# A change to a kernel

A Trainium2 kernel in Tile. Each change is traced through the code before it is run; then its result is given, and at the end why.

## The inputs

From the reference program:

~~~python
D_MODEL = 1024
BATCH = 1
SEQ = 512
DEPTH = 4
CTX_LEN = 256
GRID_W = 64
N_MIXERS = 3
N_CONV_LAYERS = (DEPTH + 2) // N_MIXERS
N_RWKV_LAYERS = (DEPTH + 1) // N_MIXERS
N_ATTN_LAYERS = DEPTH // N_MIXERS
CONV_WIDTH = 31
RWKV_HEAD = 64
RWKV_HEADS = D_MODEL // RWKV_HEAD
DECAY_LORA = 64
ICLR_LORA = 64
ATTN_HEAD = 128
ATTN_Q_HEADS = D_MODEL // 64
ATTN_KV_HEADS = ATTN_Q_HEADS // 2
ATTN_GROUP = ATTN_Q_HEADS // ATTN_KV_HEADS
ATTN_QW = ATTN_Q_HEADS * ATTN_HEAD
ATTN_KVW = ATTN_KV_HEADS * ATTN_HEAD
Q_BLOCK = 128
ROPE_THETA = 10000.0
AXIS_DIM = ATTN_HEAD // 2
NORM_EPS = 1e-6
LN_EPS = 1e-5
GN_EPS = 64e-5
kernel_name = "hybrid_conv_rwkv7_gqa_prefix_dit"
~~~

The reference program's inputs, by name, type and shape:

~~~text
x: float32 [1, 512, 1024]
c: float32 [1, 1024]
ctx: float32 [1, 256, 1024]
c_ctx: float32 [1024]
norm_g: float32 [4, 1024]
mod_w: float32 [4, 1024, 3072]
mod_b: float32 [4, 3072]
conv_w_in: float32 [2, 1024, 3072]
conv_dw: float32 [2, 31, 1024]
conv_db: float32 [2, 1024]
conv_ln_g: float32 [2, 1024]
conv_ln_b: float32 [2, 1024]
conv_w_out: float32 [2, 1024, 1024]
rwkv_mu: float32 [1, 6, 1024]
rwkv_w_r: float32 [1, 1024, 1024]
rwkv_w_k: float32 [1, 1024, 1024]
rwkv_w_v: float32 [1, 1024, 1024]
rwkv_w_g: float32 [1, 1024, 1024]
rwkv_w0: float32 [1, 2, 1024]
rwkv_w1: float32 [1, 2, 1024, 64]
rwkv_w2: float32 [1, 2, 64, 1024]
rwkv_a0: float32 [1, 2, 1024]
rwkv_a1: float32 [1, 2, 1024, 64]
rwkv_a2: float32 [1, 2, 64, 1024]
rwkv_k_k: float32 [1, 1024]
rwkv_k_a: float32 [1, 1024]
rwkv_r_k: float32 [1, 16, 64]
rwkv_ln_g: float32 [1, 1024]
rwkv_ln_b: float32 [1, 1024]
rwkv_w_o: float32 [1, 1024, 1024]
attn_w_in: float32 [1, 1024, 6144]
attn_q_g: float32 [1, 128]
attn_k_g: float32 [1, 128]
attn_w_out: float32 [1, 2048, 1024]
final_g: float32 [1024]
~~~

## The kernel

This version passes the check below. Parts that the changes do not touch are left out, as marked.

~~~python
from contextlib import ExitStack
import numpy as np
import concourse.bass as bass
import concourse.tile as tile
from concourse import mybir
F32 = mybir.dt.float32
F32R = mybir.dt.float32r
AF = mybir.ActivationFunctionType
ALU = mybir.AluOpType
AX = mybir.AxisListType
PSUM = bass.MemoryType.PSUM
DRAM = bass.MemoryType.DRAM
D = 1024
P = 128
NT = D // P
CTX = 256
SEQ = 512
TOK = CTX + SEQ
CW = 31
PAD = CW // 2
DEPTH = 4
C_ID, C_ONE, C_BLK, C_TRI, C_MASK, C_END = 0, 128, 256, 384, 512, 640
def shape_constants():
# ... lines 24 to 30 left out
    c[:, C_MASK:C_MASK + P] = np.tile(m, (2, 1))
# ... lines 32 to 41 left out
class Trunk:
    def __init__(self, tc, I, out, upto=DEPTH, dumps=None):
        self.tc, self.nc, self.I, self.out = tc, tc.nc, I, out
        self.upto, self.dumps = upto, dumps or {}
    marks = None
    def mark(self, label):
        if self.marks is not None:
            self.marks.append((int(self.nc.get_next_instruction_name()[2:]), label))
    def vec(self, name, n=1):
        b = self.vbase[name]
        return self.VT[:, b:b + NT * n]
    def load_vectors(self, ctx):
        nc, tc, I = self.nc, self.tc, self.I
        rows = []
        def add(name, ap, n):
            rows.append((name, ap, n * NT))
# ... lines 58 to 74 left out
        self.VT = self.cp.tile([P, nt * P], F32, name="VT")
        self.vbase = {}
        with tc.tile_pool(name="vr", bufs=1) as vp, tc.tile_pool(name="vps", bufs=2, space=PSUM) as vps:
            VR = vp.tile([P, nt, P], F32, name="VR")
# ... lines 79 to 89 left out
            for t in range(nt):
                ps = vps.tile([P, P], F32, name="vps")
                nc.tensor.transpose(ps, VR[:, t, :], self.ident)
                nc.vector.tensor_copy(self.VT[:, t * P:(t + 1) * P], ps)
    def wload(self, src, kt, cols, lo_eng):
        nc = self.nc
        n = kt * cols
        raw = self.wp.tile([P, 1024], F32, tag="wraw", name="wraw")
        nc.sync.dma_start(raw[:, :n].rearrange("p (k c) -> p k c", c=cols),
                          src.rearrange("(k p) c -> p k c", p=P))
        hi = self.wp.tile([P, 1024], F32R, tag="whi", name="whi")
        nc.scalar.activation(hi[:, :n], raw[:, :n], AF.Copy)
        lo = self.wp.tile([P, 1024], F32R, tag="wlo", name="wlo")
        lo_eng.tensor_tensor(out=lo[:, :n], in0=raw[:, :n], in1=hi.bitcast(F32)[:, :n], op=ALU.subtract)
        return (hi[:, :n].rearrange("p (k c) -> p k c", c=cols),
                lo[:, :n].rearrange("p (k c) -> p k c", c=cols))
    def mm3(self, segs, w, x, kt, m0=0, m=P, k0=0, first=True, last=True):
        nc = self.nc
        (wh, wl), (xh, xl) = w, x
        for k in range(kt):
            for i, (a, b) in enumerate(((wh, xh), (wh, xl), (wl, xh))):
                for ps, ts in segs:
                    nc.tensor.matmul(ps, a[:, k, m0:m0 + m], b[k0 + k][:, ts],
                                     start=first and k == 0 and i == 0,
                                     stop=last and k == kt - 1 and i == 2)
    def modulation(self, i):
# ... lines 116 to 118 left out
        for n in range(6):
            ps = self.ps_s.tile([P, 512], F32, tag="sm", name="mps")
            for h in range(2):
                raw = self.mp.tile([P, 4, 512], F32, tag="mraw", name="mraw")
# ... lines 123 to 128 left out
            row = self.mp.tile([2, 512], F32, tag="mrow", name="mrow")
            nc.vector.tensor_copy(row, ps[0:2, :])
            pt = self.ps_s.tile([P, 512], F32, tag="sm", name="mpt")
# ... lines 132 to 142 left out
    def shift_c(self, i, m, s):
        return self.modT[i][:, m, s:s + 1]
    def gate_c(self, i, m, s):
        return self.modT[i][:, 16 + m, s:s + 1]
    def stat_begin(self, lat_only=False):
        self.stat_ps = self.ps_b.tile([P, 1024], F32, tag="big", name="stat")
        self.stat_segs = [(0, CTX, SEQ)] if lat_only else [(0, CTX, SEQ), (512, 0, CTX)]
    def stat_add(self, m):
        nc = self.nc
        sq = self.tp.tile([P, TOK], F32, tag="sq", name="sq")
        for o, t0, n in self.stat_segs:
            nc.scalar.activation(sq[:, t0:t0 + n], self.xs(m, o // 512), AF.Square)
            nc.tensor.matmul(self.stat_ps[:, o:o + n], self.mean_m, sq[:, t0:t0 + n],
                             start=(m == 0), stop=(m == NT - 1))
    def stat_end(self):
        nc = self.nc
        self.rpool = ExitStack()
        rp = self.rpool.enter_context(self.tc.tile_pool(name="rp", bufs=1, side="right"))
        self.R = R = rp.tile([P, TOK], F32, tag="R", name="R", bufs=1)
        for o, t0, n in self.stat_segs:
            nc.scalar.activation(R[:, t0:t0 + n], self.stat_ps[:, o:o + n], AF.Sqrt, bias=self.eps_n)
            nc.vector.reciprocal(R[:, t0:t0 + n], R[:, t0:t0 + n])
    def segs_of(self, lat_only):
        return [(0, CTX, SEQ)] if lat_only else [(0, CTX, SEQ), (1, 0, CTX)]
    def normed(self, i, R, lat_only):
        nc = self.nc
        out = []
        for m in range(NT):
            hh, hl = self.hhi[:, m, :], self.hlo[:, m, :]
            t = self.tp.tile([P, TOK], F32, tag="t", name="t")
# ... lines 173 to 179 left out
    def conv_layer(self, i, j, lat_only, filler):
        nc, tc, I = self.nc, self.tc, self.I
# ... lines 182 to 195 left out
        with tc.tile_pool(name="cv", bufs=1) as cv, tc.tile_pool(name="cd", bufs=1, space=DRAM) as cd:
            SGD = [cd.tile([P, TOK], F32, name=f"SGD{m}", tag=f"SGD{m}") for m in range(NT)]
            Y = [cv.tile([P, nout], F32, name=f"Y{m}", tag=f"Y{m}") for m in range(NT)]
            hx = self.hx
            for m in range(NT):
                pss = []
                for part in (1, 0, 2):
                    w = self.wload(w_in[:, part * D + m * P: part * D + (m + 1) * P], NT, P, nc.gpsimd)
                    ps = self.ps_b.tile([P, 1024], F32, tag="big", name="cps")
# ... lines 205 to 208 left out
                th = cv.tile([P, 1024], F32, tag="th", name="th")
                nn = 512 + (0 if lat_only else CTX)
                nc.scalar.activation(th[:, :nn], pb[:, :nn], AF.Tanh, scale=0.5)
                yp = cv.tile([P, width], F32, tag="yp", name="yp", bufs=2)
# ... lines 213 to 219 left out
                sg = cv.tile([P, TOK], F32, tag="sg", name="sg", bufs=2)
# ... lines 221 to 227 left out
                a2 = cv.tile([P, nout], F32, tag="a2", name="a2")
                for q in range(npool):
# ... lines 230 to 233 left out
                    else:
                        a3 = cv.tile([P, nout], F32, tag="a3", name="a3")
# ... lines 236 to 245 left out
            pm = self.ps_b.tile([P, 1024], F32, tag="big", name="pm")
            pq = self.ps_b.tile([P, 1024], F32, tag="big", name="pq")
            for m in range(NT):
                sq = self.tp.tile([P, 783], F32, tag="sq", name="sqy")
# ... lines 250 to 258 left out
            mean = cv.tile([P, TOK], F32, tag="a2", name="mean")
            rs = cv.tile([P, TOK], F32, tag="a3", name="rs")
            m2 = self.tp.tile([P, TOK], F32, tag="t", name="m2")
# ... lines 262 to 266 left out
            for m in range(NT):
                z = self.tp.tile([P, TOK], F32, tag="t", name="z")
                sg = cv.tile([P, TOK], F32, tag="sg", name="sg2", bufs=2)
# ... lines 270 to 281 left out
    def out_proj(self, i, w_out, y, segs):
# ... lines 283 to 285 left out
        for m in range(NT):
            w = self.wload(w_out[:, m * P:(m + 1) * P], NT, P, nc.gpsimd)
            ps = self.ps_b.tile([P, 1024], F32, tag="big", name="ops")
# ... lines 289 to 297 left out
    def rwkv_layer(self, i, dr):
        nc, tc, I = self.nc, self.tc, self.I
        keep = lambda n: [dr.tile([P, TOK], F32, name=f"{n}{m}", tag=f"{n}{m}") for m in range(NT)]
        self.dv, self.dbv, self.dg, self.dy = (keep(n) for n in ("dv", "dbv", "dg", "dy"))
        self.dF = [dr.tile([P, 6, TOK], F32, name=f"dF{m}", tag=f"dF{m}") for m in range(NT)]
        self.dvar = dr.tile([2 * NT, TOK], F32, name="dvar", tag="dvar")
# ... lines 304 to 307 left out
        with tc.tile_pool(name="rk", bufs=1) as rk:
            self.T = [rk.tile([P, TOK], F32, name=f"T{d}", tag=f"T{d}") for d in range(2)]
# ... lines 310 to 314 left out
            self.MS = rk.tile([P, 4, NT], F32, name="MS")
# ... lines 316 to 321 left out
            self.KB = rk.tile([P, 2, NT], F32, name="KB")
            nc.vector.tensor_scalar(out=self.KB[:, 0, :], in0=ka, scalar1=-1.0, scalar2=2.0, op0=ALU.mult, op1=ALU.add)
            nc.vector.tensor_scalar(out=self.KB[:, 1, :], in0=ka, scalar1=0.5, scalar2=None, op0=ALU.mult)
            self.a0h = rk.tile([P, 2 * NT], F32, name="a0h")
# ... lines 326 to 336 left out
        with ExitStack() as c3:
            self.open_pools(c3)
            hp = c3.enter_context(tc.tile_pool(name="yp", bufs=1))
            yh = hp.tile([P, NT, TOK], F32R, name="yh")
            yl = hp.tile([P, NT, TOK], F32R, name="yl")
            rs = hp.tile([2 * NT, TOK], F32, name="rs")
# ... lines 343 to 346 left out
            sel = hp.tile([2 * NT, NT, P], F32, name="sel")
            nc.vector.tensor_copy(sel.rearrange("r m (a c) -> r (m a) c", c=64),
                                  self.ident[0:2 * NT, 0:2 * NT].unsqueeze(2).to_broadcast([2 * NT, 2 * NT, 64]))
            for m in range(NT):
                y = self.tp.tile([P, TOK], F32, tag="t", name="yt")
                nc.sync.dma_start(y, self.dy[m])
                g = self.tp.tile([P, 2, TOK], F32, tag="yg", name="yg")
                nc.sync.dma_start(g[:, 0, :], self.dbv[m])
                nc.sync.dma_start(g[:, 1, :], self.dg[m])
                pr = self.ps_b.tile([P, 1024], F32, tag="big", name="pr")
# ... lines 357 to 366 left out
    def rwkv_features(self, i, c1):
        nc, tc, I = self.nc, self.tc, self.I
        hp = c1.enter_context(tc.tile_pool(name="h1", bufs=1))
        self.mark("L1norm")
        W, MB = TOK + 3, 10
        H = [hp.tile([P, W], F32, name=f"H{m}", tag=f"H{m}") for m in range(NT)]
        XX = [hp.tile([P, W - 2], F32, name=f"XX{m}", tag=f"XX{m}") for m in range(NT)]
        segs = [(0, CTX + 1, CTX, SEQ), (1, 0, 0, CTX)]
        for m in range(NT):
# ... lines 376 to 382 left out
            t = self.tp.tile([P, 783], F32, tag="sq", name="nb")
# ... lines 384 to 389 left out
        fp = c1.enter_context(tc.tile_pool(name="f1", bufs=1))
        mu = self.vec("mu", 6)
        class Mix:
            def __init__(mx, n):
                mx.n, mx.h, mx.l = n, [], []
            def step(mx):
# ... lines 396 to 398 left out
                t = self.tp.tile([P, 783], F32, tag="mt", name="mt")
# ... lines 400 to 402 left out
                h = fp.tile([P, W - 2], F32R, tag="mh", name="mh", bufs=MB)
                nc.scalar.activation(h, t, AF.Copy)
                l = fp.tile([P, W - 2], F32R, tag="ml", name="ml", bufs=MB)
# ... lines 406 to 408 left out
            def all(mx):
                for _ in range(NT):
                    mx.step()
                return mx.h, mx.l
        self.mark("L1lora")
        def project(w, x):
            ps = self.ps_b.tile([P, 1024], F32, tag="big", name="pps")
            self.mm3([(ps[:, 0:CTX], slice(0, CTX)), (ps[:, 512:1024], slice(CTX + 1, CTX + 1 + SEQ))], w, x, NT)
            return ps
        psegs = [(0, 0, CTX), (512, CTX, SEQ)]
        def evac(dst, ps, f):
            for o, t0, n in psegs:
                f(dst[:, t0:t0 + n], ps[:, o:o + n], t0, n)
        def lora(x, name):
            wr = self.wp.tile([P, 1024], F32, tag="wraw", name="lraw")
            wv = wr.rearrange("p (k c) -> p k c", c=P)
            for d in range(2):
                nc.sync.dma_start(wv[:, :, 64 * d:64 * d + 64], I[name][0][d].rearrange("(k p) c -> p k c", p=P))
            hi = self.wp.tile([P, 1024], F32R, tag="whi", name="lhi")
            nc.scalar.activation(hi, wr, AF.Copy)
            lo = self.wp.tile([P, 1024], F32R, tag="wlo", name="llo")
            nc.vector.tensor_tensor(out=lo, in0=wr, in1=hi.bitcast(F32), op=ALU.subtract)
            return (hi.rearrange("p (k c) -> p k c", c=P), lo.rearrange("p (k c) -> p k c", c=P)), x
        def wcol(name, m):
            return self.wload(I[name][0][:, m * P:(m + 1) * P], NT, P, nc.vector)
# ... lines 434 to 447 left out
        HA, HB = slice(0, 64), slice(64, 128)
        m1, m4, mk, mv, mr, mg = (Mix(n) for n in (1, 4, 2, 3, 0, 5))
        A2 = fp.tile([P, D], F32, name="A2")
        nc.sync.dma_start(A2, I["rwkv_a2"][0].rearrange("d l c -> (d l) c"))
        AL = fp.tile([P, TOK], F32, name="AL")
# ... lines 453 to 465 left out
        def k_body(m, ps):
            k = self.tp.tile([P, TOK], F32, tag="t", name="k")
            evac(k, ps, lambda d, p, t0, n: nc.scalar.activation(d, p, AF.Copy))
            for n, h in ((1, HA), (0, HB)):
                nc.sync.dma_start(self.dF[m][h, n, :], k[h])
            kp = fp.tile([P, TOK], F32, tag="f0", name="kp", bufs=2)
            nc.gpsimd.tensor_scalar(out=kp, in0=k, scalar1=self.vec("k_k")[:, m:m + 1], scalar2=0.0, op0=ALU.mult, op1=ALU.add)
            sq = self.tp.tile([P, TOK], F32, tag="sq", name="ksq")
            nc.scalar.activation(sq, kp, AF.Square)
            return kp, sq
        def k_post(m, st):
            kp, sq = st
            pn = self.ps_b.tile([P, 1024], F32, tag="big", name="pn")
            rn = fp.tile([P, TOK], F32, tag="f1", name="rn")
            for o, t0, n in psegs:
                nc.tensor.matmul(pn[:, o:o + n], self.blk, sq[:, t0:t0 + n], start=True, stop=True)
                nc.scalar.activation(rn[:, t0:t0 + n], pn[:, o:o + n], AF.Sqrt, bias=self.eps_k)
            nc.vector.reciprocal(rn, rn)
            nc.gpsimd.tensor_tensor(out=kp, in0=kp, in1=rn, op=ALU.mult)
            for n, h in ((0, HA), (1, HB), (2, slice(0, P))):
                nc.sync.dma_start(self.dF[m][h, n, :], kp[h])
        last = phase("L1k", "rwkv_w_k", mk, mv, k_body, k_post, ahead)
        ahead = [wcol("rwkv_w_v", 0), wcol("rwkv_w_v", 1)]
        def v_body(m, ps):
            v = self.tp.tile([P, TOK], F32, tag="t", name="v")
            evac(v, ps, lambda d, p, t0, n: nc.scalar.activation(d, p, AF.Copy))
            nc.sync.dma_start(self.dv[m], v)
            if m == 0:
                last()
        def none(m, st):
            pass
        phase("L1v", "rwkv_w_v", mv, mr, v_body, none, ahead)
        ahead = [wcol("rwkv_w_r", 0), wcol("rwkv_w_r", 1)]
        def r_body(m, ps):
            r = self.tp.tile([P, TOK], F32, tag="t", name="r")
            evac(r, ps, lambda d, p, t0, n: nc.scalar.activation(d, p, AF.Copy))
            nc.sync.dma_start(self.dF[m][:, 3, :], r)
            ta = []
            for d in range(2):
                pa = self.ps_b.tile([P, 1024], F32, tag="big", name="pa")
                w = slice(64 * d, 64 * d + 64)
                t = fp.tile([P, TOK], F32, tag=f"f{d}", name=f"ta{d}", bufs=2 - d)
# ... lines 508 to 513 left out
            k = self.tp.tile([P, TOK], F32, tag="mt2", name="kl")
            for n, h in ((1, HA), (0, HB)):
                nc.sync.dma_start(k[h], self.dF[m][h, n, :])
            q = self.tp.tile([P, TOK], F32, tag="sq", name="q")
            nc.vector.scalar_tensor_tensor(out=q, in0=k, scalar=self.vec("r_k")[:, m:m + 1], in1=r, op0=ALU.mult, op1=ALU.mult)
            u = fp.tile([P, TOK], F32, tag="f2", name="u")
# ... lines 520 to 524 left out
        def r_post(m, q):
            pb = self.ps_b.tile([P, 1024], F32, tag="big", name="pb")
            v = self.tp.tile([P, TOK], F32, tag="mt2", name="vl")
            nc.sync.dma_start(v, self.dv[m])
            bv = fp.tile([P, TOK], F32, tag="f3", name="bv")
            for o, t0, n in psegs:
                nc.tensor.matmul(pb[:, o:o + n], self.blk, q[:, t0:t0 + n], start=True, stop=True)
                nc.vector.tensor_tensor(out=bv[:, t0:t0 + n], in0=pb[:, o:o + n], in1=v[:, t0:t0 + n], op=ALU.mult)
            nc.sync.dma_start(self.dbv[m], bv)
        last2 = phase("L1r", "rwkv_w_r", mr, mg, r_body, r_post, ahead)
        ahead = [wcol("rwkv_w_g", 0), wcol("rwkv_w_g", 1)]
        def g_body(m, ps):
            g = self.tp.tile([P, TOK], F32, tag="t", name="g")
            evac(g, ps, lambda d, p, t0, n: nc.scalar.activation(d, p, AF.Silu))
            nc.sync.dma_start(self.dg[m], g)
            if m == 0:
                last2()
        phase("L1g", "rwkv_w_g", mg, None, g_body, none, ahead)
    def rwkv_scan(self, c2):
        nc, tc = self.nc, self.tc
        C = 64
        HF = 384
        NQ = 6
        EH = -float(np.exp(-0.5))
        tr = c2.enter_context(tc.tile_pool(name="tr", bufs=1))
        sc = c2.enter_context(tc.tile_pool(name="scn", bufs=2))
        ds = c2.enter_context(tc.tile_pool(name="dsc", bufs=2, space=DRAM))
        ps = c2.enter_context(tc.tile_pool(name="pscan", bufs=1, space=PSUM))
        ident = self.ident
        A, B = slice(0, 64), slice(64, 128)
        self.mark("L1scan")
        RW = [sc.tile([P, P], F32, name=f"RW{d}{e}", tag=f"RW{d}{e}", bufs=1) for d in range(2) for e in range(2)]
# ... lines 557 to 560 left out
        ARP = sc.tile([P, NQ, 2 * P], F32, name="ARP", tag="ARP", bufs=1)
        nc.gpsimd.memset(ARP[A, :, P:], 0.0)
        nc.gpsimd.memset(ARP[B, :, 0:P], 0.0)
        V = [sc.tile([P, HF + 2 * C], F32, name=f"V{d}", tag=f"V{d}", bufs=1) for d in range(2)]
        for d in range(2):
            nc.gpsimd.memset(V[d][:, 0:C], 0.0)
            nc.gpsimd.memset(V[d][:, C + HF:], 0.0)
        blk2 = sc.tile([P, 2], F32, name="blk2", tag="blk2", bufs=1)
        nc.vector.tensor_copy(blk2, self.blk64[:, ::C])
        def pieces(h, d):
            if d == 0:
                return [(0, h * HF, HF)]
            return [(0, CTX + HF, HF - CTX), (HF - CTX, 0, CTX)] if h == 0 else [(0, CTX, HF)]
        def sm(name, tag="sm", bufs=2):
            return ps.tile([P, 512], F32, tag=tag, name=name, bufs=bufs)
        def aux(name):
            return sm(name, "aux")
        ch = lambda a: a.rearrange("p (q t) -> p q t", t=C)
        def feats(p, h, d, G):
            F = tr.tile([P, 5, HF], F32, tag="F", name="F")
# ... lines 581 to 592 left out
            for j in range(3):
                nc.tensor.matmul(pz[:, j * P:(j + 1) * P], self.T[d][:, h * HF + j * P:h * HF + (j + 1) * P], Rw,
                                 start=True, stop=True)
            yield
            sg = tr.tile([P, HF], F32, tag="sg", name="sg")
            nc.scalar.activation(sg, pz[:, :HF], AF.Tanh, scale=0.5)
            yield
            nc.vector.tensor_scalar(out=sg, in0=sg, scalar1=0.5, scalar2=0.5, op0=ALU.mult, op1=ALU.add)
# ... lines 601 to 604 left out
            def slot(s):
                M = tr.tile([P, HF], F32, tag="M", name="M")
                nc.gpsimd.tensor_scalar(out=M, in0=F[:, 4, :], scalar1=self.MS[:, 2 * s + 1, p:p + 1],
                                        scalar2=self.MS[:, 2 * s, p:p + 1], op0=ALU.mult, op1=ALU.add)
                nc.gpsimd.tensor_tensor(out=F[:, s, :], in0=F[:, s, :], in1=M, op=ALU.mult)
            slot(0)
            yield
            Dt = tr.tile([P, NQ, C + 1], F32, tag="Dt", name="Dt")
            iD = tr.tile([P, HF], F32, tag="sg", name="iD")
            nc.gpsimd.memset(Dt[:, :, 0:1], 1.0)
            nc.scalar.activation(Dt[:, :, 1:], ch(pc[:, :HF]), AF.Exp, scale=EH)
            slot(1)
            yield
            nc.scalar.activation(iD, pc[:, :HF], AF.Exp, scale=-EH)
            AR = sc.tile([P, NQ, 2, C], F32, tag="AR", name="AR", bufs=10)
            nc.gpsimd.tensor_tensor(out=AR[:, :, 0, :], in0=ch(fv[2]), in1=Dt[:, :, 0:C], op=ALU.mult)
            DC = sc.tile([P, NQ], F32, tag="DC", name="DC", bufs=10)
# ... lines 622 to 627 left out
            BK = tr.tile([P, NQ, 2, C], F32, tag="BK", name="BK")
# ... lines 629 to 632 left out
        def grams(p, h, d, G):
            BK = G["BK", h, d]
            GM = sc.tile([P, NQ, 2 * P], F32, tag="GM", name="GM", bufs=9)
            G["GM", h, d] = GM
            pg = {}
            def gram(u):
                if u % 2 == 0:
                    pg[u] = sm("pg").rearrange("p (e c) -> p e c", c=2 * P)
                nc.tensor.matmul(pg[u - u % 2][:, u % 2, :], BK[:, u].rearrange("p s t -> p (s t)"), ARP[:, u, :], start=True, stop=True)
            def mask(u):
                nc.vector.tensor_tensor(out=GM[:, u:u + 2, :].rearrange("p e (a c) -> p (e a) c", c=P),
                                        in0=pg[u].rearrange("p e (a c) -> p (e a) c", c=P),
                                        in1=self.mask.unsqueeze(1).to_broadcast([P, 4, P]), op=ALU.mult)
# ... lines 646 to 659 left out
            BKT = sc.tile([P, NQ, P], F32, tag="BKT", name="BKT", bufs=9)
            G["BKT", h, d] = BKT
            pt = {}
            def turn(u):
                pt[u] = sm("pt").rearrange("p (e c) -> p e c", c=P)
                for e in range(3):
                    nc.tensor.transpose(pt[u][:, e, :], BK[:, u + e].rearrange("p s t -> p (s t)"), ident)
# ... lines 667 to 673 left out
            yield
            nc.scalar.activation(BKT[:, 0:3, :], pt[0][:, 0:3], AF.Copy)
            turn(3)
            yield
            nc.scalar.activation(BKT[:, 3:6, :], pt[3][:, 0:3], AF.Copy)
            yield
        def values(p, h, G):
            VT = sc.tile([P, 2, NQ, P], F32, tag="VT", name="VT", bufs=3)
            G["VT", h] = VT
            pend = None
            for d in range(2):
                if d == 0:
                    dst = V[d][:, C:C + HF]
                else:
                    Vr = tr.tile([P, HF], F32, tag="Vr", name="Vr")
                    dst = Vr
                for o, t0, w in pieces(h, d):
                    nc.sync.dma_start(dst[:, o:o + w], self.dv[p][:, t0:t0 + w])
            yield
            for d in range(2):
                if d == 1:
                    nc.scalar.activation(V[d][:, C:C + HF], Vr[:, ::-1], AF.Copy)
                for w0, n in ((0, 4), (4, 3)):
                    pt = aux("pv").rearrange("p (e c) -> p e c", c=P)
                    for e in range(n):
                        w = w0 + e
                        nc.tensor.transpose(pt[:, e, :], V[d][:, w * C:(w + 2) * C], ident)
                    yield
                    na = min(n, NQ - w0)
                    nc.vector.tensor_copy(VT[B, d, w0:w0 + na, 0:C], pt[B, 0:na, 0:C])
                    b0 = 1 if w0 == 0 else 0
                    nc.scalar.activation(VT[A, d, w0 + b0 - 1:w0 + n - 1, C:2 * C], pt[A, b0:n, C:2 * C], AF.Copy)
                    yield
        def load_inverse(G):
            G["inst"] = inst = tr.tile([P, 32, 32], F32, tag="inst", name="inst")
            nc.sync.dma_start(inst[0:96], G["gd"].rearrange("a u s t -> (a u) s t"))
        def inverse(p, G):
            inst = G["inst"]
            Ti = tr.tile([P, 32, 32], F32, tag="Ti", name="Ti")
            nc.gpsimd.memset(Ti[0:96], 0.0)
            nc.gpsimd.memset(Ti[0:96].rearrange("p a b -> p (a b)")[:, ::33], 1.0)
            Tt = sc.tile([P, 24, C], F32, tag="Tt", name="Tt")
            G["Tt"] = Tt
            for hb in (1, 3):
                nc.gpsimd.memset(Tt[hb * 32:(hb + 1) * 32, :, 0:32], 0.0)
            yield
            for j in range(31):
                n, c = 31 - j, j + 1
                tm = tr.tile([P, 256], F32, tag="tm", name="tm")
                o = tm[0:96, 0:n * c].rearrange("p (a b) -> p a b", b=c)
                nc.vector.tensor_tensor(out=o, in0=inst[0:96, j, j + 1:32].unsqueeze(2).to_broadcast([96, n, c]),
                                        in1=Ti[0:96, j, 0:c].unsqueeze(1).to_broadcast([96, n, c]), op=ALU.mult)
                yield
                nc.vector.tensor_tensor(out=Ti[0:96, j + 1:32, 0:c], in0=Ti[0:96, j + 1:32, 0:c], in1=o, op=ALU.add)
                yield
            nc.vector.tensor_copy(inst[0:96], Ti[0:96].rearrange("p a b -> p b a"))
            td = ds.tile([4, 24, 32, 32], F32, tag="td", name="td")
            ttd = ds.tile([4, 24, 32, 32], F32, tag="ttd", name="ttd")
            nc.sync.dma_start(td.rearrange("a u s t -> (a u) s t"), Ti[0:96])
            nc.sync.dma_start(ttd.rearrange("a u s t -> (a u) s t"), inst[0:96])
            TP = tr.tile([P, 24, 32], F32, tag="TP", name="TP")
            for hb in range(4):
                rows = slice(hb * 32, (hb + 1) * 32)
                if hb % 2 == 0:
                    nc.sync.dma_start(TP[rows], td[hb].rearrange("u s t -> s u t"))
                c0 = (hb % 2) * 32
                nc.sync.dma_start(Tt[rows, :, c0:c0 + 32], ttd[hb].rearrange("u s t -> s u t"))
            G["TP"] = TP
            yield
        def inverse64(p, G):
            X = TP = G["TP"]
            Tt = G["Tt"]
            px = {}
            def left(g):
                px[g] = aux("px")
                for u in range(12):
                    GM = G["GM", g, u // 6]
                    for r0 in (0, 64):
                        nc.tensor.matmul(px[g][r0 + 32:r0 + 64, u * 32:(u + 1) * 32],
                                         GM[r0:r0 + 32, u % 6, r0 * 2 + 32:r0 * 2 + 64], TP[r0:r0 + 32, g * 12 + u, :],
                                         start=True, stop=True)
            def keep(g):
                for r0 in (32, 96):
                    r = slice(r0, r0 + 32)
                    nc.vector.tensor_copy(X[r, g * 12:g * 12 + 12, :], px[g][r, 0:384].rearrange("p (u c) -> p u c", c=32))
            def right(g):
                for u in range(12):
                    for r0 in (0, 64):
                        nc.tensor.matmul(px[g][r0:r0 + 32, u * 32:(u + 1) * 32], X[r0 + 32:r0 + 64, g * 12 + u, :],
                                         Tt[r0 + 32:r0 + 64, g * 12 + u, 32:64], start=True, stop=True)
            def store(g):
                for r0 in (0, 64):
                    r = slice(r0, r0 + 32)
                    nc.scalar.activation(Tt[r, g * 12:g * 12 + 12, 32:64], px[g][r, 0:384].rearrange("p (u c) -> p u c", c=32), AF.Copy)
            left(0)
            yield
            keep(0)
            left(1)
            yield
            keep(1)
            right(0)
            yield
            store(0)
            right(1)
            yield
            store(1)
            yield
        def place(p, h, G):
            for d in range(2):
                GM, AR = G["GM", h, d], G["AR", h, d]
                for hd, rows in ((0, A), (1, B)):
                    nc.scalar.activation(GM[rows, :, hd * P:hd * P + C], AR[rows, :, 0, :], AF.Copy)
                yield
        def scan(p, d, G):
            if d == 0:
                G["O"] = sc.tile([P, TOK], F32, tag="O", name="O")
            O, Tt = G["O"], G["Tt"]
            for i in range(12):
                h, q = divmod(i, NQ)
                VT, GM, AR, BKT = (G["VT", h], *(G[n, h, d] for n in ("GM", "AR", "BKT")))
                dc = G["DC", h, d][:, q:q + 1]
                hc = lambda hd: slice(hd * C, (hd + 1) * C)
                pc = ps.tile([P, 3, C], F32, tag=f"c{d}", name=f"c{d}")
                pO = ps.tile([P, C], F32, tag=f"o{d}", name=f"o{d}")
# ... lines 798 to 804 left out
                Z = sc.tile([P, C], F32, tag=f"Z{d}", name="Z", bufs=1)
                nc.scalar.activation(Z, pc[:, 0, :], AF.Copy)
                if 0 < i < 11:
                    SD = sc.tile([P, C], F32, tag=f"SD{d}", name="SD", bufs=1)
                    for hd, own in ((0, A), (1, B)):
                        nc.scalar.activation(SD[own], VT[own, d, q, hc(hd)], AF.Copy, scale=dc[own])
                yield
                tu = (h * 2 + d) * NQ + q
# ... lines 813 to 815 left out
                nc.vector.tensor_copy(VT[A, d, q, 0:C], pc[A, 1, :])
                nc.scalar.activation(VT[B, d, q, C:2 * C], pc[B, 1, :], AF.Copy)
                yield
                if i < 11:
# ... lines 820 to 825 left out
                if i < 11:
                    h2, q2 = divmod(i + 1, NQ)
                    for hd, own in ((0, A), (1, B)):
                        S = G["VT", h2][own, d, q2, hc(hd)]
# ... lines 830 to 836 left out
                if i in (0, 1, 4, 5, 6, 7):
                    nc.scalar.activation(oc, pO, AF.Copy)
                else:
                    nc.vector.tensor_tensor(out=oc, in0=pO, in1=oc, op=ALU.add)
                yield
        def centre(p, G):
            O = G["O"]
            n = CTX
            vr = tr.tile([2, TOK], F32, tag="vr", name="vr")
            pm, sq = {}, {}
            def mean(t):
                pm[t] = aux("gm")
                nc.tensor.matmul(pm[t][:, :n], self.blk64, O[:, t * n:(t + 1) * n], start=True, stop=True)
            def take(t):
                o = O[:, t * n:(t + 1) * n]
                nc.vector.tensor_tensor(out=o, in0=o, in1=pm[t][:, :n], op=ALU.subtract)
                sq[t] = tr.tile([P, n], F32, tag="osq", name="osq")
                nc.scalar.activation(sq[t], o, AF.Square)
            def var(t):
                nc.tensor.matmul(pm[t][0:2, n:2 * n], blk2, sq[t], start=True, stop=True)
            def keep(t):
                nc.scalar.activation(vr[:, t * n:(t + 1) * n], pm[t][0:2, n:2 * n], AF.Copy)
            mean(0)
            yield
            take(0)
            mean(1)
            yield
            var(0)
            yield
            keep(0)
            take(1)
            yield
            var(1)
            mean(2)
            yield
            keep(1)
            take(2)
            yield
            var(2)
            nc.sync.dma_start(self.dy[p], O)
            yield
            keep(2)
            nc.sync.dma_start(self.dvar[2 * p:2 * p + 2, :], vr)
            yield
        def named(g, label):
            while True:
                self.mark(label)
                try:
                    v = next(g)
                except StopIteration:
                    return
                yield v
        GS = [{} for _ in range(NT)]
        for p in range(NT):
            GS[p]["gd"] = ds.tile([4, 24, 32, 32], F32, tag="gd", name="gd", bufs=3)
        quarters = [(p, h, d) for p in range(NT) for h in range(2) for d in range(2)]
        empty = lambda: iter(())
        fg = [named(feats(*q, GS[q[0]]), f"feats{n}") for n, q in enumerate(quarters)]
        gg = [named(grams(*q, GS[q[0]]), f"grams{n}") for n, q in enumerate(quarters)]
        FEATS = {1: 0, 3: 1, 5: 2, 7: 3, 9: 4, 10: 5, 12: 6, 16: 7, 17: 8}
        GRAMS = (2, 4, 6, 8, 10, 12, 13, 14, 15)
        def stream():
            if fg:
                next(fg[0])
            for n in range(-1, len(quarters)):
                for s in range(18):
# ... lines 903 to 905 left out
                    else:
                        if s in GRAMS and n >= 0:
                            next(gg[n])
                        if s in FEATS and n + 1 < len(quarters):
                            next(fg[n + 1])
                    yield
        def side(p):
            nxt = 0 <= p + 1 < NT
            G = GS[p + 1] if nxt else None
            plan = {}
            def put(s, f):
                plan.setdefault(s, []).append(f)
            def run(g, slots):
                for s in slots:
                    put(s, lambda g=g: next(g, None))
            if p >= 1:
                run(named(centre(p - 1, GS[p - 1]), f"centre{p - 1}"), range(10, 18))
            if nxt:
                run(named(values(p + 1, 0, G), f"values{p + 1}"), range(0, 9))
                put(17, lambda: load_inverse(G))
                iv = named(inverse(p + 1, G), f"inverse{p + 1}")
                run(iv, (19, 51))
                run(named(values(p + 1, 1, G), f"values{p + 1}"), range(50, 59))
                run(named(inverse64(p + 1, G), f"inverse64{p + 1}"), range(63, 68))
                run(named(place(p + 1, 0, G), f"place{p + 1}"), range(68, 70))
                run(named(place(p + 1, 1, G), f"place{p + 1}"), range(70, 72))
            for s in range(72):
                if nxt and 20 <= s < 51:
                    next(iv)
                yield
                if nxt and 20 <= s < 51:
                    next(iv)
                for f in plan.get(s, ()):
                    f()
                yield
        ET = mybir.EngineType
        with tc.manual_schedule(engines={nc.tensor.engine, nc.vector.engine, nc.scalar.engine, nc.gpsimd.engine}):
            X = stream()
            for _ in range(4 * 18):
                next(X)
            for p in range(-1, NT):
                Y = side(p)
                chain = [named(scan(p, d, GS[p]), f"scan{p}") for d in range(2)] if p >= 0 else None
                for s in range(72):
                    if chain:
# ... lines 951 to 955 left out
                    next(Y)
            for _ in named(centre(NT - 1, GS[NT - 1]), f"centre{NT - 1}"):
                pass
    def open_x(self):
        self.xpool = ExitStack()
        self.xcpool = ExitStack()
        xp = self.xpool.enter_context(self.tc.tile_pool(name="xp", bufs=1, side="right"))
        self.xl = [xp.tile([P, SEQ], F32, name=f"xl{m}", tag=f"xl{m}") for m in range(NT)]
        xc = self.xcpool.enter_context(self.tc.tile_pool(name="xcp", bufs=1, side="right"))
        self.xc = [xc.tile([P, CTX], F32, name=f"xc{m}", tag=f"xc{m}") for m in range(NT)]
    def xs(self, m, s):
        return self.xc[m] if s else self.xl[m]
    def open_pools(self, c):
        self.ps_b = c.enter_context(self.tc.tile_pool(name="ps_b", bufs=3, space=PSUM))
        self.ps_s = c.enter_context(self.tc.tile_pool(name="ps_s", bufs=2, space=PSUM))
        self.wp = c.enter_context(self.tc.tile_pool(name="wp", bufs=3))
        self.tp = c.enter_context(self.tc.tile_pool(name="tp", bufs=2))
    def dump_x(self, name, s):
        if name not in self.dumps:
            return
        for m in range(NT):
            self.nc.sync.dma_start(self.dumps[name][m * P:(m + 1) * P, :], self.xs(m, s))
    def build(self, ctx):
        nc, tc, I = self.nc, self.tc, self.I
        self.cp = cp = ctx.enter_context(tc.tile_pool(name="const", bufs=1))
        C = cp.tile([P, C_END], F32, name="C")
# ... lines 982 to 984 left out
        self.mean_m = cp.tile([P, P], F32, name="mean_m")
        nc.vector.memset(self.mean_m, 1.0 / D)
        self.blk64 = cp.tile([P, P], F32, name="blk64")
        nc.vector.tensor_scalar(out=self.blk64, in0=self.blk, scalar1=1.0 / 64, scalar2=None, op0=ALU.mult)
        eps = cp.tile([P, 4], F32, name="eps")
# ... lines 990 to 992 left out
        self.modT = [cp.tile([P, 24, 2], F32, name=f"modT{i}", tag=f"modT{i}") for i in range(DEPTH)]
        self.gs = [cp.tile([P, NT, 2], F32, name=f"gs{i}", tag=f"gs{i}") for i in range(DEPTH)]
        self.load_vectors(ctx)
        self.sc = cp.tile([P, NT, 2], F32, name="sc")
# ... lines 997 to 1002 left out
        with ExitStack() as c0:
            self.open_pools(c0)
            self.mp = c0.enter_context(tc.tile_pool(name="mp", bufs=2))
            hp = c0.enter_context(tc.tile_pool(name="hp", bufs=1))
            self.hhi = hp.tile([P, NT, TOK], F32R, name="hhi")
            self.hlo = hp.tile([P, NT, TOK], F32R, name="hlo")
            self.hx = ([self.hhi[:, m, :] for m in range(NT)], [self.hlo[:, m, :] for m in range(NT)])
            mod0 = self.modulation(0)
            with tc.tile_pool(name="xin", bufs=2) as xin:
                for t in range(TOK // P):
                    xt = xin.tile([P, D], F32, name="xt")
                    src = I["ctx"][0][t * P:(t + 1) * P, :] if t < 2 else I["x"][0][(t - 2) * P:(t - 1) * P, :]
                    nc.sync.dma_start(xt, src)
                    for g in range(2):
                        ps = self.ps_s.tile([P, 512], F32, tag="sm", name="xps")
# ... lines 1018 to 1030 left out
            def fill():
                for i in range(1, DEPTH):
                    yield from self.modulation(i)
# ... lines 1034 to 1038 left out
        with tc.tile_pool(name="dr", bufs=1, space=DRAM) as dr:
# ... lines 1040 to 1048 left out
        with ExitStack() as c3:
            self.open_pools(c3)
            hp = c3.enter_context(tc.tile_pool(name="hp", bufs=1))
            self.hhi = hp.tile([P, NT, TOK], F32R, name="hhi3")
            self.hlo = hp.tile([P, NT, TOK], F32R, name="hlo3")
# ... lines 1054 to 1056 left out
    def final(self, c3):
        nc, tc = self.nc, self.tc
        self.mark("final")
        fp = c3.enter_context(tc.tile_pool(name="fp", bufs=2))
        fg = fp.tile([P, D], F32, name="fg", bufs=1)
        nc.sync.dma_start(fg, self.I["final_g"].rearrange("(a d) -> a d", a=1).partition_broadcast(P).rearrange("p a d -> p (a d)"))
        for t in range(SEQ // P):
            ps = self.ps_b.tile([P, D], F32, tag="big", name="fps")
            for m in range(NT):
                nc.tensor.transpose(ps[:, m * P:(m + 1) * P], self.xl[m][:, t * P:(t + 1) * P], self.ident)
            o = fp.tile([P, D], F32, tag="fo", name="fo")
            ss = fp.tile([P, 2], F32, tag="ss", name="ss")
            nc.scalar.activation(o, ps, AF.Square, accum_out=ss[:, 0:1])
            nc.scalar.activation(ss[:, 1:2], ss[:, 0:1], AF.Sqrt, scale=1.0 / D, bias=self.eps_n)
            nc.vector.reciprocal(ss[:, 1:2], ss[:, 1:2])
            nc.vector.scalar_tensor_tensor(out=o, in0=ps, scalar=ss[:, 1:2], in1=fg, op0=ALU.mult, op1=ALU.mult)
            nc.sync.dma_start(self.out[0][t * P:(t + 1) * P, :], o)
    def attn_layer(self, i):
        nc, tc, I = self.nc, self.tc, self.I
        HD, QW, KVW = 128, 2048, 1024
        SCALE = HD ** -0.5
        w_in, w_out = I["attn_w_in"][0], I["attn_w_out"][0]
        with ExitStack() as c:
            self.ps_b = c.enter_context(tc.tile_pool(name="aps_b", bufs=2, space=PSUM))
            sm = c.enter_context(tc.tile_pool(name="aps_s", bufs=4, space=PSUM))
            hp = c.enter_context(tc.tile_pool(name="ah", bufs=1))
            self.mark("L2norm")
            self.hhi = hp.tile([P, NT, TOK], F32R, name="hhi2")
            self.hlo = hp.tile([P, NT, TOK], F32R, name="hlo2")
            hx = ([self.hhi[:, m, :] for m in range(NT)], [self.hlo[:, m, :] for m in range(NT)])
            with tc.tile_pool(name="atp", bufs=2) as self.tp:
# ... lines 1088 to 1091 left out
            self.wp = c.enter_context(tc.tile_pool(name="awp", bufs=2))
            self.tp = c.enter_context(tc.tile_pool(name="atq", bufs=1))
            cs = c.enter_context(tc.tile_pool(name="acs", bufs=1))
            ap = c.enter_context(tc.tile_pool(name="ap", bufs=1))
            tabs = {}
            with tc.tile_pool(name="agn", bufs=1) as gp:
                rt = gp.tile([P, 2, 4, HD], F32, name="rt")
                for n in range(2):
                    nc.sync.dma_start(rt[:, n], I["rope"][n].rearrange("(t p) d -> p t d", p=P))
                for nm in ("q", "k"):
                    g = cs.tile([P, HD], F32, name=f"g{nm}", tag=f"g{nm}")
                    nc.sync.dma_start(g, I[f"attn_{nm}_g"].partition_broadcast(P).rearrange("p a d -> p (a d)"))
                    sw = gp.tile([P, HD], F32, name=f"sw{nm}", tag=f"sw{nm}")
# ... lines 1105 to 1107 left out
                    for n, gg in ((0, g), (1, sw)):
                        t = cs.tile([P, 4, HD], F32, name=f"tab{nm}{n}", tag=f"tab{nm}{n}")
# ... lines 1110 to 1112 left out
            def project_tok(c0, toks):
                banks = [sm.tile([P, 2, 256], F32, tag="sm", name="pj") for _ in range((len(toks) + 1) // 2)]
                outs = [(banks[n // 2][:, n % 2, :], t) for n, t in enumerate(toks)]
                for kh in range(2):
                    wh, wl = self.wload(w_in[kh * 512:(kh + 1) * 512, c0:c0 + 256], 4, 256, nc.gpsimd)
                    for n, (o, t) in enumerate(outs):
                        ts = slice(t * P, (t + 1) * P)
                        for k in range(4):
                            xh, xl = hx[0][kh * 4 + k][:, ts], hx[1][kh * 4 + k][:, ts]
                            for e, (a, b) in enumerate(((xh, wh), (xh, wl), (xl, wh))):
                                nc.tensor.matmul(o, a, b[:, k, :], start=kh == 0 and k == 0 and e == 0 and n % 2 == 0,
                                                 stop=kh == 1 and k == 3 and e == 2 and n % 2 == 1)
                return outs
            def rms_heads(outs, raw, ss):
                for n, (o, t) in enumerate(outs):
                    nc.vector.tensor_copy(raw[:, n, :], o)
                    for hd in range(2):
                        j = ap.tile([P, HD], F32, tag="junk", name="junk", bufs=2)
                        nc.scalar.activation(j, o[:, hd * HD:(hd + 1) * HD], AF.Square, accum_out=ss[:, n, hd:hd + 1])
            def rope_to(raw, ss, n, lt, nm):
                r = raw[:, n, :]
# ... lines 1134 to 1140 left out
                t1 = ap.tile([P, 2, HD], F32, tag="t1", name="t1")
                nc.vector.tensor_tensor(out=t1, in0=rv, in1=tabs[nm, 0][:, lt].unsqueeze(1).to_broadcast([P, 2, HD]), op=ALU.mult)
                t2 = ap.tile([P, 2, HD], F32, tag="t2", name="t2")
# ... lines 1144 to 1150 left out
            def split(hi, lo, src):
                nc.scalar.activation(hi, src, AF.Copy)
                nc.vector.tensor_tensor(out=lo, in0=src, in1=hi.bitcast(F32), op=ALU.subtract)
            def rstd(ss, n):
                nc.scalar.activation(ss[:, :n], ss[:, :n], AF.Sqrt, scale=1.0 / HD, bias=self.eps_n)
                nc.vector.reciprocal(ss[:, :n], ss[:, :n])
            for g in range(4):
                self.mark(f"L2kv{g}")
                outs = project_tok(QW + g * 256, range(6))
                rawk = ap.tile([P, 6, 256], F32, tag="rawk", name="rawk")
                ss = ap.tile([P, 6, 2], F32, tag="ssk", name="ssk")
                rms_heads(outs, rawk, ss)
                outs = project_tok(QW + KVW + g * 256, range(6))
                Vh = ap.tile([P, 6, 256], F32R, tag="Vh", name="Vh")
                Vl = ap.tile([P, 6, 256], F32R, tag="Vl", name="Vl")
# ... lines 1166 to 1170 left out
                Kh = ap.tile([P, 2, TOK], F32R, tag="Kh", name="Kh")
                Kl = ap.tile([P, 2, TOK], F32R, tag="Kl", name="Kl")
                for hd in range(2):
                    for t0, n in ((0, 4), (4, 2)):
                        pt = sm.tile([P, 4, P], F32, tag="sm", name="kt")
# ... lines 1176 to 1179 left out
                OGh = ap.tile([P, 4, SEQ], F32R, tag="OGh", name="OGh")
                OGl = ap.tile([P, 4, SEQ], F32R, tag="OGl", name="OGl")
# ... lines 1182 to 1184 left out
                def queries(kv):
                    outs = project_tok(g * 512 + kv * 256, range(2, 6))
                    rawq = ap.tile([P, 4, 256], F32, tag="rawq", name="rawq")
                    ss = ap.tile([P, 4, 2], F32, tag="ssq", name="ssq")
# ... lines 1189 to 1192 left out
                    for hd in range(2):
                        pt = sm.tile([P, 4, P], F32, tag="sm", name="qt")
                        for e in range(4):
                            nc.tensor.transpose(pt[:, e, :], rawq[:, e, hd * HD:(hd + 1) * HD], self.ident)
                        qh = ap.tile([P, SEQ], F32R, tag="qh", name="qh", bufs=2)
                        ql = ap.tile([P, SEQ], F32R, tag="ql", name="ql", bufs=2)
                        split(qh, ql, pt.rearrange("p a b -> p (a b)"))
                        heads[2 * kv + hd] = (qh, ql)
                def scores(n):
# ... lines 1202 to 1204 left out
                    for qt in range(4):
                        qs = slice(qt * P, (qt + 1) * P)
                        ps = self.ps_b.tile([P, 1024], F32, tag="big", name="sps")
# ... lines 1208 to 1210 left out
                        st = ap.tile([P, 4], F32, tag="st", name="st", bufs=4)
                        nc.vector.tensor_reduce(out=st[:, 0:1], in_=ps[:, :TOK], op=ALU.max, axis=AX.X)
                        nc.vector.tensor_scalar(out=st[:, 1:2], in0=st[:, 0:1], scalar1=-SCALE, scalar2=None, op0=ALU.mult)
                        p = ap.tile([P, TOK], F32, tag="P", name="Pm", bufs=4)
# ... lines 1215 to 1219 left out
                def attend(n, Pr):
                    kv = n // 2
                    w = self.wload(w_in[:, QW + 2 * KVW + (g * 4 + n) * HD:QW + 2 * KVW + (g * 4 + n + 1) * HD], NT, HD, nc.gpsimd)
                    pg = sm.tile([P, SEQ], F32, tag="sm", name="pgt")
                    self.mm3([(pg, slice(CTX, TOK))], w, hx, NT)
                    th = ap.tile([P, SEQ], F32, tag="th", name="th")
                    nc.scalar.activation(th, pg, AF.Tanh, scale=0.5)
                    nc.vector.scalar_tensor_tensor(out=th, in0=th, scalar=1.0, in1=pg, op0=ALU.add, op1=ALU.mult)
                    po = sm.tile([P, SEQ], F32, tag="sm", name="po")
                    for kt in range(6):
                        pt = sm.tile([P, 4, P], F32, tag="sm", name="ptp")
                        for qt in range(4):
                            nc.tensor.transpose(pt[:, qt, :], Pr[qt][:, kt * P:(kt + 1) * P], self.ident)
                        ph = ap.tile([P, SEQ], F32R, tag="ph", name="ph", bufs=2)
                        pl = ap.tile([P, SEQ], F32R, tag="pl", name="pl", bufs=2)
# ... lines 1235 to 1238 left out
                    og = ap.tile([P, SEQ], F32, tag="og", name="og")
# ... lines 1240 to 1252 left out
                for m2 in range(0, NT, 2):
                    w = self.wload(w_out[g * 512:(g + 1) * 512, m2 * P:(m2 + 2) * P], 4, 256, nc.gpsimd)
                    for e in range(2):
                        m = m2 + e
                        ps = sm.tile([P, SEQ], F32, tag="sm", name="pop")
# ... lines 1258 to 1264 left out
def trunk(tc, I, out, upto=DEPTH, dumps=None):
    with ExitStack() as ctx:
        t = Trunk(tc, I, out, upto, dumps)
        t.build(ctx)
        t.rpool.close()
        t.xcpool.close()
        t.xpool.close()
_INS = ['x', 'c', 'ctx', 'c_ctx', 'norm_g', 'mod_w', 'mod_b',
# ... lines 1273 to 1277 left out
def kernel(**inputs):
# ... lines 1279 to 1284 left out
    arrays, I = {}, {}
    for name, a in given.items():
        arrays[f"in_{name}_dram"] = a
        I[name] = nc.dram_tensor(f"in_{name}_dram", a.shape, mybir.dt.from_np(a.dtype), kind="ExternalInput").ap()
    out = nc.dram_tensor("out_0_dram", (1, SEQ, D), F32, kind="ExternalOutput").ap()
# ... lines 1290 to 1294 left out
~~~

## The check

Each version is built for the chip and then run in the instruction-level simulator with its race detector on. The run must end, and the outputs must be finite and agree with the reference within bounds. A version can fail by a data race, a semaphore race, a deadlock, NaN or inf, wrong values, a read of memory that it has not written, or a refusal by the build. The simulator fills memory that was never written with NaN and refuses most reads of bytes that still belong to an earlier tile. Tile gives a tile its slot at its first write; tiles of one tag take their slots in the order in which the code first writes them, while other ready work may be reordered; a deadlock over slots is found when the kernel is built. The race detector takes semaphore waits and drains, with what follows from them, as order. Queue order serves between TensorE's matmuls and transposes, except in the row-tile case below; on another engine it does not order a compute instruction's write after an earlier compute instruction's read, whatever the distance. It also counts as data races, when nothing orders them, two engines on one PSUM bank and 32-partition quadrant, reads included; two matmuls from different row tiles of one tiling mode into one bank and quadrant; and two Pool instructions in which different Q7 cores both read or both write the same 16 partitions, the cores being counted from each operand's start partition. A wait on an engine's compute instruction covers its earlier compute instructions. Most reads of SBUF or PSUM bytes last written under another tensor's name are refused, padding included.

## Change 1, to the kernel above

~~~diff
--- before.py
+++ after.py
@@ -691,8 +691,6 @@
                     nc.sync.dma_start(dst[:, o:o + w], self.dv[p][:, t0:t0 + w])
             yield
             for d in range(2):
-                if d == 1:
-                    nc.scalar.activation(V[d][:, C:C + HF], Vr[:, ::-1], AF.Copy)
                 for w0, n in ((0, 4), (4, 3)):
                     pt = aux("pv").rearrange("p (e c) -> p e c", c=P)
                     for e in range(n):
@@ -703,6 +701,8 @@
                     nc.vector.tensor_copy(VT[B, d, w0:w0 + na, 0:C], pt[B, 0:na, 0:C])
                     b0 = 1 if w0 == 0 else 0
                     nc.scalar.activation(VT[A, d, w0 + b0 - 1:w0 + n - 1, C:2 * C], pt[A, b0:n, C:2 * C], AF.Copy)
+                    if d == 0 and w0 == 0:
+                        nc.scalar.activation(V[1][:, C:C + HF], Vr[:, ::-1], AF.Copy)
                     yield
         def load_inverse(G):
             G["inst"] = inst = tr.tile([P, 32, 32], F32, tag="inst", name="inst")
@@ -850,30 +850,39 @@
             def take(t):
                 o = O[:, t * n:(t + 1) * n]
                 nc.vector.tensor_tensor(out=o, in0=o, in1=pm[t][:, :n], op=ALU.subtract)
-                sq[t] = tr.tile([P, n], F32, tag="osq", name="osq")
-                nc.scalar.activation(sq[t], o, AF.Square)
             def var(t):
                 nc.tensor.matmul(pm[t][0:2, n:2 * n], blk2, sq[t], start=True, stop=True)
             def keep(t):
                 nc.scalar.activation(vr[:, t * n:(t + 1) * n], pm[t][0:2, n:2 * n], AF.Copy)
+            def square(t):
+                sq[t] = tr.tile([P, n], F32, tag="osq", name="osq")
+                nc.scalar.activation(sq[t], O[:, t * n:(t + 1) * n], AF.Square)
             mean(0)
             yield
+            mean(1)
+            yield
             take(0)
-            mean(1)
+            yield
+            take(1)
+            square(0)
+            yield
+            mean(2)
             yield
             var(0)
             yield
             keep(0)
-            take(1)
+            take(2)
+            square(1)
+            yield
+            nc.sync.dma_start(self.dy[p], O)
             yield
             var(1)
-            mean(2)
             yield
             keep(1)
-            take(2)
+            square(2)
+            yield
             yield
             var(2)
-            nc.sync.dma_start(self.dy[p], O)
             yield
             keep(2)
             nc.sync.dma_start(self.dvar[2 * p:2 * p + 2, :], vr)
@@ -919,13 +928,13 @@
                 for s in slots:
                     put(s, lambda g=g: next(g, None))
             if p >= 1:
-                run(named(centre(p - 1, GS[p - 1]), f"centre{p - 1}"), range(10, 18))
+                run(named(centre(p - 1, GS[p - 1]), f"centre{p - 1}"), range(2, 15))
             if nxt:
-                run(named(values(p + 1, 0, G), f"values{p + 1}"), range(0, 9))
+                run(named(values(p + 1, 0, G), f"values{p + 1}"), [0] + list(range(15, 23)))
                 put(17, lambda: load_inverse(G))
                 iv = named(inverse(p + 1, G), f"inverse{p + 1}")
                 run(iv, (19, 51))
-                run(named(values(p + 1, 1, G), f"values{p + 1}"), range(50, 59))
+                run(named(values(p + 1, 1, G), f"values{p + 1}"), [40] + list(range(52, 60)))
                 run(named(inverse64(p + 1, G), f"inverse64{p + 1}"), range(63, 68))
                 run(named(place(p + 1, 0, G), f"place{p + 1}"), range(68, 70))
                 run(named(place(p + 1, 1, G), f"place{p + 1}"), range(70, 72))
~~~

### Trace

1. The diff, hunk by hunk.
 - Hunk 1, `values`: removes the ScalarE copy `V[d][:, C:C + HF]` from `Vr[:, ::-1]` at the head of `d == 1`. Touches V[1], `Vr` (pool `tr`, bufs=1).
 - Hunk 2, `values`: adds the same copy, to `V[1]`, after the first ScalarE evacuation of `d == 0, w0 == 0`.
 - Hunk 3, `centre`: splits the square out of `take` into `square(t)`, and reorders `mean`, `take`, `square`, `var`, `keep` and the `dy` store. Touches O, `osq` (pool `tr`, bufs=1), `vr`, and PSUM tiles `gm`, tag "aux".
 - Hunk 4, `side`: `centre` moves to slots 2..14, `values(p+1, 0)` to 0 and 15..22, `values(p+1, 1)` to 40 and 52..59.

2. Hunks 1 and 2: is V[1] written before it is transposed? `values` first issues the DMAs: d=0 into V[0], d=1 into `Vr`, then yields. Trip d=0, w0=0: four transposes of V[0], yield, VectorE copy, ScalarE copy, then the new `nc.scalar.activation(V[1][:, C:C + HF], Vr[:, ::-1], AF.Copy)`, yield. Trip d=0, w0=4 follows, then d=1 transposes of V[1]. The write comes one whole group before the first read, and Tile draws the dependence. `Vr` is bound, because the load loop ran d=1 before the first yield. The operand is SBUF to SBUF on ScalarE, unchanged from the old line. Closed by the position of the `d == 0 and w0 == 0` branch.

3. Could the earlier write into V[1] clobber a live reader? V[1]'s former readers are the previous half's d=1 transposes. `values(p+1, 0)` ends at slot 22 and `values(p+1, 1)` starts its loads at slot 40; the latter ends at 59, and the next p starts at slot 0. The calls do not overlap. V[0] and `Vr` are likewise refilled only after the preceding call has issued its last read. No hazard here.

4. Yield counts against slots. `values` yields 1 + 2*2*2 = 9 times; `[0] + list(range(15, 23))` has 9 entries and `[40] + list(range(52, 60))` has 9. `centre` after the change: mean0, mean1, take0, take1+square0, mean2, var0, keep0+take2+square1, dy, var1, keep1+square2, empty, var2, keep2: 13 yields. `range(2, 15)` is 13. Counts agree, so no step is dropped.

5. VT tile, tag "VT", bufs=3. In scan p, (p,0) and (p,1) are live and (p+1,0) takes the third slot at 15..22. (p+1,1) is first written at slot 53 or so and needs (p,0). Six slots per scan trip puts trips 0..5 before slot 36 (the exact body of `side`'s caller and `scan` is partly left out), and trip 5 already looks ahead to h=1. (p,0) has been finished with by slot 52. This closes on the printed `divmod(i, NQ)`.

6. `osq` in `centre`, one slot. square(0) writes it, var(0) reads it at the sixth step, square(1) rewrites it in the seventh, var(1) reads it in the ninth, square(2) rewrites it in the tenth, var(2) reads it in the twelfth. Each rewrite follows the only reader in written order. O: `square(t)` reads what `take(t)` wrote in an earlier or the same step, VectorE before ScalarE; the `dy` store follows take(2). All of O has been centred by then, and later squares only read it. Fine.

7. The "aux" PSUM tiles. `def aux(name): return sm(name, "aux")` and `sm(..., bufs=2)` gives the tag two slots. The shape `[P, 512]` F32 is 2 KiB per partition, one bank. The pool's tags sum to sm 2 + aux 2 + c0, c1, o0, o1 = 8 banks, and the Trainium skill's PSUM page gives 8 banks per partition, so two aux slots it is.
 Which accesses keep pm[t] alive? mean(t) writes `pm[t][:, :n]`, take(t) reads it, var(t) writes `pm[t][0:2, n:2 * n]`, keep(t) reads that. So pm[t] is released only after keep(t).

8. Run the old order: mean0 takes slot a; take0; mean1 takes slot b; var0; keep0 releases a; take1; then `var(1)`, `mean(2)`. The third tile is first written after keep(0). At most two were live.
 Run the new order, slots 2..8:
 - slot 2: mean(0) writes pm[0], slot a.
 - slot 3: mean(1) writes pm[1], slot b.
 - slot 4: take(0) reads a. slot 5: take(1) reads b, square(0).
 - slot 6: mean(2) first writes pm[2], and needs a slot.
 - slot 7: var(0) writes pm[0].
 - slot 8: keep(0) reads pm[0]; only now could a be released.
 - slot 10 and 11: var(1), keep(1); only then b.
 At slot 6 both a and b still have later accessors, so no slot can be free.

9. Question: can the third tile's wait be met by work that is ahead of it? Its matmul is a TensorE instruction and waits for the release of pm[0]. That release waits for keep(0) on ScalarE, keep(0) waits for var(0) on TensorE. var(0) stands behind mean(2) in TensorE's written order. The whole scan runs under `tc.manual_schedule(engines={nc.tensor.engine, nc.vector.engine, nc.scalar.engine, nc.gpsimd.engine})`, whose name and engine list indicate that these engines keep the order as written. On the chip matmuls also start and complete in program order, as the Trainium skill's TensorE page states. So mean(2) → keep(0) → var(0) → mean(2) is a cycle. pm[1]'s release is reached through var(1), still later, and gives no way out.

10. Could the scheduler escape by moving var(0) up? Outside a manual schedule it might: var(0) is not a first write, and its inputs (`blk2`, sq[0]) are ready. Inside the manual block TensorE's order is given by the code. An escape would depend on the builder ignoring that order, which nothing printed suggests.

11. Are other aux users relevant? `values`' `pv` at 16..22 and `inverse64`'s `px` at 63..67 do not fall into slots 2..14. `feats` is partly left out and may take aux tiles too; that could only add to the demand for two slots. `inverse64` itself holds only px[0] and px[1], which fits.

12. When is it first met? `if p >= 1:` places the first `centre`, for p-1 = 0, in side(1). The final `centre(NT - 1, ...)` loop has the same order, so every call has the cycle. Since slot cycles are found at build, nothing runs before it.

13. Weighing. The `values` move, the slot lists, `osq`, VT and O close. The `centre` reorder asks for a third aux tile while both earlier ones await `keep`, which needs a `var` that is queued behind it on TensorE. This holds for each call and does not depend on timing. The forecast is a deadlock over the two "aux" slots, reported while the kernel is built; the small remaining doubt is whether the builder may still hoist var(0).

Verdict before the run: it deadlocks (chance of passing: 5 in 100).

### Result

The version deadlocked.

~~~text
DeadlockException: Deadlock detected!
Tile Vr_8709 (needed by I-8710, InstDMACopy from kernel.py::691) is waiting for a slot of tag 'Vr' (without tag= or offset=, a tile's tag is its name) of pool 'tr' (bufs=1); all of that tag's slots are held by Vr_8157.
Tile F_8368 (needed by I-8369, InstDMACopy from kernel.py::582) is waiting for a slot of tag 'F' (without tag= or offset=, a tile's tag is its name) of pool 'tr' (bufs=1); all of that tag's slots are held by F_8141.
Tile gm_8222 (needed by I-8223, InstMatmult from kernel.py::849) is waiting for a slot of tag 'aux' of pool 'pscan' (bufs=2); all of that tag's slots are held by gm_8178, gm_8186.
If the tiles on a line above must be live at the same time, raise bufs= for their tag or give some of them another tag.
  line 1299, in kernel: with tile.TileContext(nc, schedule_with_timeline_sim=True) as tc:
~~~

## Trying a fix

Steps 8 and 9 found it: gm_8178 and gm_8186 are pm[0] and pm[1], gm_8222 is pm[2], waiting on mean(2)'s matmul. Vr_8709 and F_8368 likely queue behind it. One gm tile at a time also leaves the other aux slot to left-out users.

~~~diff
--- before.py
+++ after.py
@@ -860,26 +860,26 @@
             mean(0)
             yield
+            take(0)
+            yield
+            square(0)
+            yield
+            var(0)
+            yield
+            keep(0)
             mean(1)
             yield
-            take(0)
-            yield
             take(1)
-            square(0)
-            yield
+            yield
+            square(1)
+            yield
+            var(1)
+            yield
+            keep(1)
             mean(2)
             yield
-            var(0)
-            yield
-            keep(0)
             take(2)
-            square(1)
-            yield
+            yield
+            square(2)
             nc.sync.dma_start(self.dy[p], O)
-            yield
-            var(1)
-            yield
-            keep(1)
-            square(2)
-            yield
             yield
             var(2)
~~~

Each mean now follows the keep that releases the previous gm tile, so centre needs one aux slot. Its yields remain 13 for slots 2 to 14, and each osq rewrite follows its var. The split square and the moved slots stay. The remaining risk is feats, likely holding aux or other tiles in slots 2 to 9, and a second fault in the moved values that the deadlock hid; neither looks probable. Chance of passing: 86 in 100.

The patched version passed the check.

The run confirms that the reordered `centre`, at 13 yields, builds and passes with the moved slots; the patched version was not run on a chip. It cures the cycle but adds more order than needed: with two aux slots it was enough that `mean(2)` stood behind `keep(0)` in written order, as in the original kernel, so that `keep(0)` could run and release pm[0], while the patch also gives up `mean(1)` beside a live pm[0], which the original kernel had. What `feats` holds was a guess at left-out lines.

## Why change 1 failed

The deciding rule is over slots and queue order together: when all slots of a tag are held, the release of at least one of them must not depend on the new tile's first write, whether through data or through the order kept on any engine. Here both releases depended on it, because `var(0)` and `var(1)` stood behind `mean(2)` on TensorE. It follows from `bufs=2` and from `tc.manual_schedule`. Before the change `keep(0)` stood one step ahead of `mean(2)`, so at most two tiles were live.

On a chip. The build stops while the instructions are being ordered, so no program exists and nothing reaches a chip.

The trace in hindsight. Steps 7 to 9 decided it.

Step 11 is false in "`pv` at 16..22": in the failing version the first transposes into `pv` are placed at slot 15, since the loads take slot 0 and the eight further steps take 15..22. Its conclusion about slots 2..14 stands.

Steps 9 and 10 rested on a reading of `tc.manual_schedule`; the deadlock settles that `var(0)` was not hoisted. Step 11 also left `feats` open: the message shows only `gm` tiles holding aux. Step 5 rested on left-out scan lines; the patched version, which keeps the slots of `values(p + 1, 1)`, deadlocked on no VT tile.

To carry over. When stages of a software pipeline are reordered under a manual schedule, count the tiles of each tag still awaiting a later access at every first write. If that count equals `bufs`, follow what each release waits for, through data and through each engine's order. If every one leads back to that write, the build deadlocks. The last access may be on another engine, as `keep(0)` was on ScalarE, while an instruction that it needs stands behind the write.
